# Pairing of the two stick-breaking heads per key block in the head schedule, with a new cum layout and a reordered start-up sequence

A Trainium2 kernel in raw Bass, reviewed for correctness before it was run.

## The reference

~~~python
import jax, jax.numpy as jnp
from jax import lax
import numpy as np
D_MODEL = 1024
BATCH = 1
SEQ = 512
DEPTH = 1
CHUNK = 64
Q_BLOCK = 128
SB_HEADS = 8
SB_HEAD_DIM = 64
SB_WIDTH = SB_HEADS * SB_HEAD_DIM
RET_HEADS = 4
RET_KEY_DIM = 128
RET_VALUE_DIM = 128
RET_QK_WIDTH = RET_HEADS * RET_KEY_DIM
RET_V_WIDTH = RET_HEADS * RET_VALUE_DIM
D_FF = 4 * D_MODEL
RMS_EPS = 1e-6
GN_EPS = 1e-5
ROPE_BASE = 10000.0
SPLIT_SIZES = (SB_WIDTH, SB_WIDTH, SB_WIDTH,
               RET_QK_WIDTH, RET_QK_WIDTH, RET_V_WIDTH, RET_V_WIDTH,
               D_MODEL, D_MODEL)
SPLIT_POINTS = tuple(int(p) for p in np.cumsum(SPLIT_SIZES)[:-1])
W_IN_COLS = int(sum(SPLIT_SIZES))
kernel_name = "sandwich_macaron_stickbreak_retention_hybrid"
def rms_norm(x, g):
    xf = x.astype(jnp.float32)
    y = xf * lax.rsqrt(jnp.mean(xf * xf, axis=-1, keepdims=True) + RMS_EPS)
    return (y * g.astype(jnp.float32)).astype(x.dtype)
def swiglu(h, w_gate, w_up, w_down):
    return (jax.nn.silu(h @ w_gate) * (h @ w_up)) @ w_down
def rotary(x, pos):
    half = x.shape[-1] // 2
    inv_freq = ROPE_BASE ** (-jnp.arange(half, dtype=jnp.float32) / half)
    ang = pos[:, None] * inv_freq[None, :]
    cos = jnp.cos(ang)[None, :, None, :]
    sin = jnp.sin(ang)[None, :, None, :]
    x1, x2 = x[..., :half], x[..., half:]
    return jnp.concatenate([x1 * cos - x2 * sin, x1 * sin + x2 * cos], axis=-1)
def stick_breaking_attention(q, k, v):
    seq = q.shape[1]
    scale = q.shape[-1] ** -0.5
    outs = []
    for i in range(seq // Q_BLOCK):
        start, end = i * Q_BLOCK, (i + 1) * Q_BLOCK
        qb = q[:, start:end]
        kb = k[:, :end]
        vb = v[:, :end]
        z = jnp.einsum('bqhd,bkhd->bhqk', qb, kb) * scale
        t_pos = start + jnp.arange(Q_BLOCK)
        s_pos = jnp.arange(end)
        causal = s_pos[None, :] < t_pos[:, None]
        log_keep = jnp.where(causal, jax.nn.log_sigmoid(-z), 0.0)
        suffix = lax.cumsum(log_keep, axis=3, reverse=True)
        between = jnp.concatenate(
            [suffix[..., 1:], jnp.zeros_like(suffix[..., :1])], axis=-1)
        w = jnp.where(causal, jnp.exp(jax.nn.log_sigmoid(z) + between), 0.0)
        outs.append(jnp.einsum('bhqk,bkhd->bqhd', w, vb))
    return jnp.concatenate(outs, axis=1)
def retention_chunkwise(q, k, v, log_gamma):
    b, seq, h, dk = q.shape
    dv = v.shape[-1]
    n = seq // CHUNK
    qc = q.reshape(b, n, CHUNK, h, dk)
    kc = k.reshape(b, n, CHUNK, h, dk)
    vc = v.reshape(b, n, CHUNK, h, dv)
    idx = jnp.arange(CHUNK, dtype=jnp.float32)
    diff = idx[:, None] - idx[None, :]
    inner_decay = jnp.where(diff[None] >= 0,
                            jnp.exp(jnp.maximum(diff, 0.0)[None] * log_gamma[:, None, None]),
                            0.0)
    scores = jnp.einsum('bnchd,bnmhd->bnhcm', qc, kc) * inner_decay
    inner = jnp.einsum('bnhcm,bnmhe->bnche', scores, vc)
    k_decay = jnp.exp((CHUNK - 1 - idx)[:, None] * log_gamma[None, :])
    chunk_kv = jnp.einsum('bnmhd,bnmhe->nbhde', kc * k_decay[None, None, :, :, None], vc)
    chunk_decay = jnp.exp(CHUNK * log_gamma)[None, :, None, None]
    def step(state, kv):
        return chunk_decay * state + kv, state
    _, prev_states = lax.scan(step, jnp.zeros((b, h, dk, dv), jnp.float32), chunk_kv)
    q_decay = jnp.exp((idx + 1.0)[:, None] * log_gamma[None, :])
    cross = jnp.einsum('bnchd,nbhde->bnche', qc * q_decay[None, None, :, :, None], prev_states)
    return (inner + cross).reshape(b, seq, h, dv)
def head_group_norm(o):
    mu = jnp.mean(o, axis=-1, keepdims=True)
    var = jnp.mean(jnp.square(o - mu), axis=-1, keepdims=True)
    return (o - mu) * lax.rsqrt(var + GN_EPS)
def setup_inputs(seed: int = 0) -> dict:
    key = jax.random.key(seed)
    ks = jax.random.split(key, 20)
    def dense(k, fan_in, fan_out):
        return jax.random.normal(k, (DEPTH, fan_in, fan_out), jnp.float32) * fan_in ** -0.5
    def gain(k):
        return 1.0 + 0.02 * jax.random.normal(k, (DEPTH, D_MODEL), jnp.float32)
    return {
        "x": jax.random.normal(ks[0], (BATCH, SEQ, D_MODEL), jnp.float32),
        "g_ffn1_pre": gain(ks[1]),
        "g_ffn1_post": gain(ks[2]),
        "w_ffn1_gate": dense(ks[3], D_MODEL, D_FF),
        "w_ffn1_up": dense(ks[4], D_MODEL, D_FF),
        "w_ffn1_down": dense(ks[5], D_FF, D_MODEL),
        "g_mix_pre": gain(ks[6]),
        "w_in": dense(ks[7], D_MODEL, W_IN_COLS),
        "w_proj_sb": dense(ks[8], SB_WIDTH, D_MODEL),
        "w_proj_ret": dense(ks[9], RET_V_WIDTH, D_MODEL),
        "w_out": dense(ks[10], D_MODEL, D_MODEL),
        "g_mix_post": gain(ks[11]),
        "g_ffn2_pre": gain(ks[12]),
        "g_ffn2_post": gain(ks[13]),
        "w_ffn2_gate": dense(ks[14], D_MODEL, D_FF),
        "w_ffn2_up": dense(ks[15], D_MODEL, D_FF),
        "w_ffn2_down": dense(ks[16], D_FF, D_MODEL),
    }
def reference(x, g_ffn1_pre, g_ffn1_post, w_ffn1_gate, w_ffn1_up, w_ffn1_down,
              g_mix_pre, w_in, w_proj_sb, w_proj_ret, w_out, g_mix_post,
              g_ffn2_pre, g_ffn2_post, w_ffn2_gate, w_ffn2_up, w_ffn2_down):
    b, seq, _ = x.shape
    f32 = jnp.float32
    pos = jnp.arange(seq, dtype=f32)
    log_gamma = jnp.log(1.0 - 2.0 ** (-5.0 - jnp.arange(RET_HEADS, dtype=f32)))
    for l in range(DEPTH):
        h = rms_norm(x, g_ffn1_pre[l])
        x = x + 0.5 * rms_norm(swiglu(h, w_ffn1_gate[l], w_ffn1_up[l], w_ffn1_down[l]),
                               g_ffn1_post[l])
        h = rms_norm(x, g_mix_pre[l])
        proj = h @ w_in[l]
        (q_sb, k_sb, v_sb, q_r, k_r, v_r, g_r,
         gate_sb, gate_ret) = jnp.split(proj, SPLIT_POINTS, axis=-1)
        shp_sb = (b, seq, SB_HEADS, SB_HEAD_DIM)
        o_sb = stick_breaking_attention(q_sb.reshape(shp_sb).astype(f32),
                                        k_sb.reshape(shp_sb).astype(f32),
                                        v_sb.reshape(shp_sb).astype(f32))
        o_sb = o_sb.reshape(b, seq, SB_WIDTH).astype(x.dtype)
        shp_qk = (b, seq, RET_HEADS, RET_KEY_DIM)
        qr = rotary(q_r.reshape(shp_qk).astype(f32), pos)
        kr = rotary(k_r.reshape(shp_qk).astype(f32), pos) * RET_KEY_DIM ** -0.5
        vr = v_r.reshape(b, seq, RET_HEADS, RET_VALUE_DIM).astype(f32)
        o_r = head_group_norm(retention_chunkwise(qr, kr, vr, log_gamma))
        o_r = (o_r.reshape(b, seq, RET_V_WIDTH) * jax.nn.silu(g_r.astype(f32))).astype(x.dtype)
        merged = (jax.nn.sigmoid(gate_sb) * (o_sb @ w_proj_sb[l])
                  + jax.nn.sigmoid(gate_ret) * (o_r @ w_proj_ret[l]))
        x = x + rms_norm(merged @ w_out[l], g_mix_post[l])
        h = rms_norm(x, g_ffn2_pre[l])
        x = x + 0.5 * rms_norm(swiglu(h, w_ffn2_gate[l], w_ffn2_up[l], w_ffn2_down[l]),
                               g_ffn2_post[l])
    return x
_drawn_inputs = setup_inputs
def setup_inputs(seed=0):
    import zlib
    import numpy as np
    out = dict(_drawn_inputs(seed))
    spreads = {}
    factors = {'g_ffn1_pre': 2.904,
     'g_ffn1_post': 4.391,
     'g_mix_post': 11.022,
     'g_ffn2_pre': 19.849,
     'g_ffn2_post': 33.831}
    for name, (base, spread) in spreads.items():
        noise = np.random.default_rng([zlib.crc32(name.encode()), seed]).standard_normal(out[name].shape)
        drawn = base * np.exp(spread * noise) if base else spread * noise
        out[name] = __import__('jax').numpy.asarray(drawn.astype(out[name].dtype))
    for name, factor in factors.items():
        out[name] = (out[name] * factor).astype(out[name].dtype)
    return out
~~~

## The kernel before

This version passed the check below.

Parts that the change does not touch are left out, as marked.

~~~python
from contextlib import ExitStack
import numpy as np
import concourse.bass as bass
from concourse import mybir
ALU = mybir.AluOpType
ACT = mybir.ActivationFunctionType
F32 = mybir.dt.float32
F32R = mybir.dt.float32r
P = 128
T = 512
D = 1024
KD = D // P
TT = T // P
FF = 4096
NF = FF // P
SBH, SBD = 8, 64
RH, RD = 4, 128
PAIRS = SBH * SBD // P
RMS_EPS, GN_EPS = 1e-6, 1e-5
ARENA = 212832
UNIT = KD * P
SLOTS = 4
AHEAD = 2
U_UP1 = 0
U_DOWN1 = U_UP1 + 2 * NF
U_V = U_DOWN1 + NF
U_HEADS = U_V + 8
U_MERGE = U_HEADS + 5 * PAIRS
U_OUT = U_MERGE + 4 * KD
U_UP2 = U_OUT + KD
U_DOWN2 = U_UP2 + 2 * NF
U_END = U_DOWN2 + NF
C_QSB, C_KSB, C_VSB, C_QR, C_KR, C_VR, C_GR, C_GATE_SB, C_GATE_RET = 0, 4, 8, 12, 16, 20, 24, 28, 36
IDENT, EPS, MEAN, NEG_TRI, NEG_ONES = 0, 128, 130, 258, 386
CONST_COLS = 514
CONST_BYTES = 2080
LINE = 2048
def constants():
# ... lines 39 to 49 left out
    decay = (decay * RD ** -0.5).astype(np.float32)
    half = RD // 2
    inv = (np.float32(10000.0) ** (-np.arange(half, dtype=np.float32) / np.float32(half))).astype(np.float32)
    ang = (np.arange(T, dtype=np.float32)[None, :] * inv[:, None]).astype(np.float32)
    cos, sin = np.cos(ang.astype(np.float64)), np.sin(ang.astype(np.float64))
    rope = np.stack([np.concatenate([cos, cos]), np.concatenate([sin, -sin])], 1).astype(np.float32)
    return c, decay, rope
FILLS = [("q", 0), ("k", 0)]
for _p in range(PAIRS):
    FILLS += [("qr", _p), ("kr", _p)] + ([("q", _p + 1), ("k", _p + 1)] if _p + 1 < PAIRS else []) + [("g", _p)]
FILL_COL = {"q": C_QSB, "k": C_KSB, "qr": C_QR, "kr": C_KR, "g": C_GR}
def schedule_heads():
    tiles = [(p, hh, b) for p in range(PAIRS) for hh in range(3) for b in reversed(range(TT))]
    fill = [("mm", f, k) for f in range(len(FILLS)) for k in range(KD)]
    fill += [("gate", j, k) for j in range(2) for k in range(KD)]
    per_pair = 12
    gn_at = {4: "a", 5: "b", 6: "c", 7: "d", 8: "e", 10: "f"}
    groups = []
    for n in range(len(tiles) + 12):
        group = []
        if n < len(tiles):
            group.append(("z", tiles[n]))
        if 2 <= n < len(tiles) + 2 and tiles[n - 2][1] < 2:
            group.append(("s", tiles[n - 2]))
        if 4 <= n < len(tiles) + 4:
            group.append(("o", tiles[n - 4]))
        p, r = n // per_pair, n % per_pair
        if r == 11 and p < PAIRS:
            group.append(("sb_out", p))
        if p >= 1 and r in gn_at:
            group.append(("gn_" + gn_at[r], p - 1))
        groups.append(group)
    lead, last = 2 * KD + 4, per_pair * PAIRS - 6
    need = (len(FILLS) - 1) * KD
    events, at = fill[:lead], lead
    for n, group in enumerate(groups):
        events += group
        upto = lead + (need - lead) * (n + 1) // last if n < last else (
            need + (len(fill) - need) * (n + 1 - last) // (len(groups) - last))
        events += fill[at:upto]
        at = upto
    return events
def build(nc, x, gains, w_gate1, w_up1, w_down1, w_in, w_proj_sb, w_proj_ret, w_out,
          w_gate2, w_up2, w_down2, const, decay_t, rope_t, out):
    with ExitStack() as ctx:
        base = -(-nc.sbuf_base // 32) * 32
        ctx.enter_context(nc.sbuf_tensor("arena", [P, ARENA // 4], F32))
# ... lines 97 to 121 left out
        a_lo, e = place("a_lo", [P, SLOTS, T], F32R, at=e)
        gate_s, e = place("gate_s", [P, 2, T], at=e)
        xn, en = place("xn", [P, 2, D], at=region)
        g_b, en = place("g_b", [P, 3, D], at=en)
        junk, en = place("junk", [P, D], at=en)
        sp, e3 = place("sp", [P, 3, T], at=region)
        wt, e3 = place("wt", [P, 4, T], at=e3)
        gn_c, e3 = place("gn_c", [P, T], at=e3)
        gn_t, e3 = place("gn_t", [P, T], at=e3)
        cum, e3 = place("cum", [P, 3, T - P], at=e3)
        assert e3 <= en
        v_sb, e3 = place("v_sb", [P, TT, T], at=en)
        v_r, e3 = place("v_r", [P, TT, T], at=e3)
        qk_hi, e3 = place("qk_hi", [P, 2, 2, T], F32R, at=e3)
        qk_lo, e3 = place("qk_lo", [P, 2, 2, T], F32R, at=e3)
        qk_r, e3 = place("qk_r", [P, 2, T], at=e3)
        g_r, e3 = place("g_r", [P, T], at=e3)
        proj_t, e3 = place("proj_t", [P, T], at=e3)
        oe = (small_at - 4 * PAIRS * T * 4) // LINE * LINE
        assert e3 <= oe, (e3, oe)
        o_sb_hi, e4 = place("o_sb_hi", [P, PAIRS, T], F32R, at=oe)
        o_sb_lo, e4 = place("o_sb_lo", [P, PAIRS, T], F32R, at=e4)
        o_r_hi, e4 = place("o_r_hi", [P, RH, T], F32R, at=e4)
        o_r_lo, e4 = place("o_r_lo", [P, RH, T], F32R, at=e4)
# ... lines 146 to 151 left out
        ps = ctx.enter_context(nc.psum_tensor("ps", [P, 8, T], F32))
        def sem(name):
            return ctx.enter_context(nc.semaphore(name))
# ... lines 155 to 166 left out
        q_hi_done, q_lo_done, rope_mul, rope_done, g_copied = (
            sem("q_hi_done"), sem("q_lo_done"), sem("rope_mul"), sem("rope_done"), sem("g_copied"))
        z_ready, l_step, sp_raw, sp_ready, cum_done, s_done = (
            sem("z_ready"), sem("l_step"), sem("sp_raw"), sem("sp_ready"), sem("cum_done"), sem("s_done"))
        w_raw_done, w_masked, w_ret, o_done = sem("w_raw_done"), sem("w_masked"), sem("w_ret"), sem("o_done")
        osb_hi_done, osb_lo_done = sem("osb_hi_done"), sem("osb_lo_done")
# ... lines 173 to 175 left out
        gn_v, or_hi_done, or_lo_done = sem("gn_v"), sem("or_hi_done"), sem("or_lo_done")
        sig_done, tm_done, m_done, m_hi_done, m_lo_done = (
            sem("sig_done"), sem("tm_done"), sem("m_done"), sem("m_hi_done"), sem("m_lo_done"))
        out_stored = sem("out_stored")
        def wait(eng, s, value):
            if isinstance(value, int) and value <= 0:
                return
            eng.wait_ge(s, value)
        def cum_count(i):
            return 3 * (i // 4) + min(i % 4 + 1, 3) if i >= 0 else 0
        def c(col, n=P):
            return cst[:, col:col + n]
        events = schedule_heads()
        score_tiles = [e[1] for e in events if e[0] == "z"]
        sb_tiles = [t for t in score_tiles if t[1] < 2]
        ret_tiles = [t for t in score_tiles if t[1] == 2]
        o_tiles = [e[1] for e in events if e[0] == "o"]
        s_tiles = [e[1] for e in events if e[0] == "s"]
        assert o_tiles == score_tiles and s_tiles == sb_tiles
        O_SB, O_RET, FILL = 4, 5, 6
        GATE_BANK = (6, 7)
        G_PRE1, G_POST1, G_PRE_MIX, G_POST_MIX, G_PRE2, G_POST2 = range(6)
        G_SLOT = (0, 1, 2, 0, 1, 2)
        LAST = SLOTS
        def merge_bank(par, j):
            return ((6, 7, 0, 1), (2, 3, 4, 5))[par][j]
        def half_units(stage_unit):
            return UNIT // 2 if stage_unit % 4 >= 2 else UNIT
        def unit_cols(u):
            return half_units(u - U_MERGE) if U_MERGE <= u < U_OUT else UNIT
        def bank_pair(t):
            return ps[:, 2 * t:2 * t + 2, :]
        def tok(t):
            return slice(t * P, (t + 1) * P)
        block = ctx.enter_context(nc.Block())
        @block.sync
        def _(sp_eng):
            def load(u, slot, src, cols=UNIT):
                wait(sp_eng, w_lo_done, u - (SLOTS - 1))
                dst = w_raw[:, slot, 0:cols].rearrange("p (k c) -> p k c", k=src.shape[1])
                sp_eng.dma_start(dst, src).then_inc(raw_full[slot], 16)
# ... lines 217 to 222 left out
            def ffn_loads(u0, wg, wu, wd):
# ... lines 224 to 228 left out
                    for j in range(SLOTS):
                        load(i + u0 + 2 * NF + j, j, rows(wd, i + j))
                up(0)
                with sp_eng.Fori(1, NF // 2) as turn:
                    i = turn * 2
                    up(i)
                with sp_eng.Fori(0, NF // SLOTS) as turn:
                    i = turn * SLOTS
                    down(i)
            for t in (0, 2):
                sp_eng.dma_start(x_tok[:, t, :], x[tok(t), :]).then_inc(x_in[t], 16)
            ffn_loads(U_UP1, w_gate1, w_up1, w_down1)
            sp_eng.wait_ge(a_lo_done, 12)
            gain(G_POST1)
            gain(G_PRE_MIX)
            u = U_V
            for c0 in (C_VSB, C_VR):
                for j in range(4):
                    src = w_in[2 * j * P:(2 * j + 2) * P, c0 * P:c0 * P + T].rearrange("(k p) c -> p k c", p=P)
# ... lines 248 to 266 left out
            for t in range(TT - 1):
                sp_eng.wait_ge(x_done, 2 * TT + t + 1)
                sp_eng.dma_start(out[tok(t), :], x_tok[:, t, :]).then_inc(out_stored, 16)
            for half in range(2):
                sp_eng.wait_ge(x_done, 3 * TT + half)
                cs = slice(half * T, (half + 1) * T)
                sp_eng.dma_start(out[tok(TT - 1), cs], x_tok[:, TT - 1, cs]).then_inc(out_stored, 16)
            sp_eng.wait_ge(out_stored, 16 * (TT + 1))
        @block.tensor
        def _(pe):
            def evacuated(f):
# ... lines 278 to 282 left out
                else:
                    pe.wait_ge(g_copied, p + 1)
            def bank_read(i):
                tile = score_tiles[i]
                if tile[1] < 2:
                    pe.wait_ge(w_raw_done, sb_tiles.index(tile) + 1)
                else:
                    pe.wait_ge(w_ret, ret_tiles.index(tile) + 1)
            def product(bank, w_at, src_hi, src_lo, first, last, out_cols=slice(0, T)):
                (slot, col) = w_at
                wh, wl = w_hi[:, slot, col:col + P], w_lo[:, slot, col:col + P]
                pe.matmul(ps[:, bank, out_cols], wh, src_hi, start=first, stop=False)
                pe.matmul(ps[:, bank, out_cols], wh, src_lo, start=False, stop=False)
                return pe.matmul(ps[:, bank, out_cols], wl, src_hi, start=False, stop=last)
            def row_product(bank, s_hi, s_lo, slot, col, first, last):
                wh, wl = w_hi[:, slot, col:col + T], w_lo[:, slot, col:col + T]
                pe.matmul(ps[:, bank, :], s_hi, wh, start=first, stop=False)
                pe.matmul(ps[:, bank, :], s_hi, wl, start=False, stop=False)
                return pe.matmul(ps[:, bank, :], s_lo, wh, start=False, stop=last)
            def unit(u, slot, bank, hi, lo, nk=KD):
                pe.wait_ge(w_lo_done, u + 1)
                for k in range(nk):
                    last = product(bank, (slot, k * P), hi[:, k, :], lo[:, k, :], k == 0, k == nk - 1)
                last.then_inc(unit_done, 1)
            def transposed(n, t):
# ... lines 308 to 310 left out
                mm.then_inc(xt_done, 1)
            def half_unit(u, j, half):
                if half == 0:
                    pe.wait_ge(w_lo_done, u + j + 1)
# ... lines 315 to 330 left out
            def down(fi, u0):
                ud = u0 + 2 * NF
                def step(f, slot, tiles=range(TT), first=False):
                    pe.wait_ge(w_lo_done, f + ud + 1)
                    pe.wait_ge(a_lo_done, f + NF * fi + 1)
# ... lines 336 to 416 left out
            for ev in events:
                if ev[0] == "mm":
                    f, k = ev[1], ev[2]
                    u = U_HEADS + f
                    if k == 0:
                        pe.wait_ge(w_lo_done, u + 1)
                        if f < 2:
                            pe.wait_ge(v_copied, 8)
                        else:
                            evacuated(f - 2)
                    mm = product(FILL + f % 2, (u % SLOTS, k * P), h_hi[:, k, :], h_lo[:, k, :],
                                 k == 0, k == KD - 1)
                    if k == KD - 1:
                        mm.then_inc(unit_done, 1)
                elif ev[0] == "z":
                    p, hh, b = ev[1]
                    W = T - b * P
                    if b == TT - 1 and hh == 0:
                        pe.wait_ge(q_lo_done, 2 * p + 2)
                    if b == TT - 1 and hh == 2:
                        pe.wait_ge(rope_done, 2 * p + 2)
                    if nz >= 4:
                        bank_read(nz - 4)
                    bank = ps[:, nz % 4, 0:W]
                    keys, queries = slice(b * P, (b + 1) * P), slice(b * P, T)
                    if hh < 2:
                        r = slice(hh * SBD, (hh + 1) * SBD)
                        q_h, q_l = qk_hi[r, p % 2, 0, queries], qk_lo[r, p % 2, 0, queries]
                        k_h, k_l = qk_hi[r, p % 2, 1, keys], qk_lo[r, p % 2, 1, keys]
                        pe.matmul(bank, k_h, q_h, start=True, stop=False)
                        pe.matmul(bank, k_h, q_l, start=False, stop=False)
                        mm = pe.matmul(bank, k_l, q_h, start=False, stop=True)
                    else:
                        mm = pe.matmul(bank, qk_r[:, 1, keys], qk_r[:, 0, queries], start=True, stop=True)
                    mm.then_inc(z_ready, 1)
                    nz += 1
                elif ev[0] == "s":
                    p, hh, b = ev[1]
                    W = T - b * P
                    zi = score_tiles.index(ev[1])
                    pe.wait_ge(sp_ready, ns + 1)
                    mm = pe.matmul(ps[:, zi % 4, 0:W], c(NEG_TRI), sp[:, ns % 3, 0:W], start=False, stop=True,
                                   skip_group_check=True)
                    if b < TT - 1:
                        pe.wait_ge(cum_done, 3 * (ns // 4) + (TT - 1 - b))
                        mm = pe.matmul(ps[:, zi % 4, P:W], c(NEG_ONES), cum[:, (b + 1) % 3, b * P:T - P],
                                       start=False, stop=True, skip_group_check=True)
                    mm.then_inc(s_done, 1)
                    ns += 1
                elif ev[0] == "o":
                    p, hh, b = ev[1]
                    W = T - b * P
                    if hh < 2:
                        pe.wait_ge(w_masked, sb_tiles.index(ev[1]) + 1)
                        if hh == 0 and b == TT - 1 and p:
                            pe.wait_ge(osb_lo_done, p)
                        o = ps[hh * SBD:(hh + 1) * SBD, O_SB, b * P:T]
                        vv = v_sb[:, b, p * P + hh * SBD:p * P + (hh + 1) * SBD]
                    else:
                        pe.wait_ge(w_ret, ret_tiles.index(ev[1]) + 1)
                        if b == TT - 1 and p:
                            pe.wait_ge(gn_std, p)
                        o = ps[:, O_RET, b * P:T]
                        vv = v_r[:, b, p * P:(p + 1) * P]
                    pe.matmul(o, vv, wt[:, no % 4, 0:W], start=(b == TT - 1), stop=True,
                              skip_group_check=True).then_inc(o_done, 1)
                    no += 1
                elif ev[0] == "gate":
# ... lines 485 to 491 left out
                elif ev[0] == "gn_b":
                    pe.wait_ge(gn_copied, ev[1] + 1)
                    pe.matmul(ps[:, O_RET, :], c(MEAN), gn_t[:, :], start=True, stop=True).then_inc(gn_mean, 1)
                elif ev[0] == "gn_d":
                    pe.wait_ge(gn_squared, ev[1] + 1)
                    pe.matmul(ps[:, O_RET, :], c(MEAN), gn_t[:, :], start=True, stop=True).then_inc(gn_var, 1)
            pe.wait_ge(osb_lo_done, PAIRS)
            def merge(d, par, waits, first=0):
                for j, (hi, lo, nk) in enumerate(((h_hi, h_lo, KD), (h_hi, h_lo, KD),
                                                  (o_sb_hi, o_sb_lo, PAIRS), (o_r_hi, o_r_lo, RH))):
                    if j < first:
                        continue
                    if waits and j < 2:
                        pe.wait_ge(sig_done, d * 2 - 3 + j)
                    if waits and j >= 2:
                        pe.wait_ge(tm_done, d * 2 - 5 + j)
                    if not waits and par == 0 and j == 3:
                        pe.wait_ge(or_lo_done, RH)
                    unit(d * 4 + U_MERGE + j, j, merge_bank(par, j), hi, lo, nk)
# ... lines 511 to 560 left out
            for j in range(4):
                half_unit(U_UP2, j, 1)
            up_rest(1, U_UP2)
            down(1, U_UP2)
            for t in range(TT):
                last_down(1, U_UP2, t)
        @block.scalar
        def _(act_eng):
            act_eng.dma_start(cst[:, 0:MEAN], const[:, 0:MEAN]).then_inc(ident_in, 16)
            act_eng.dma_start(x_tok[:, 1, :], x[tok(1), :]).then_inc(x_in[1], 16)
            act_eng.dma_start(g_b[:, 0, :], gains[G_PRE1].unsqueeze(0).broadcast_to([P, D])).then_inc(g_in[G_PRE1], 16)
            act_eng.dma_start(x_tok[:, 3, :], x[tok(3), :]).then_inc(x_in[3], 16)
            def split(u, slot, turn, cols=UNIT):
                act_eng.wait_ge(raw_full[slot], turn * 16 + 16)
                wait(act_eng, unit_done, u - (SLOTS - 1))
                act_eng.activation(w_hi[:, slot, 0:cols], w_raw[:, slot, 0:cols], ACT.Copy).then_inc(w_hi_done, 1)
            def split_u(u):
                if u < U_END:
                    split(u, u % SLOTS, u // SLOTS, unit_cols(u))
            def y_spread(n, t, last_unit):
                if t < TT - 1:
                    act_eng.wait_ge(y_ready, (TT - 1) * n + t + 1)
                else:
                    act_eng.wait_ge(unit_done, last_unit + 1)
                act_eng.activation(junk[:, :], bank_pair(t).rearrange("p b c -> p (b c)"), ACT.Square,
                                   accum_out=ssq[:, t:t + 1]).then_inc(y_squared, 1)
                act_eng.wait_ge(y_squared, TT * n + t + 1)
                act_eng.activation(std[:, t:t + 1], ssq[:, t:t + 1], ACT.Sqrt, bias=cst[:, EPS:EPS + 1], scale=1.0 / D
                                   ).then_inc(y_std, 1)
            def x_spread(n, t):
                if n == 0:
                    act_eng.wait_ge(x_in[t], 16)
                else:
                    act_eng.wait_ge(x_done, TT * (n - 1) + t + 1)
# ... lines 595 to 597 left out
                act_eng.activation(std[:, TT + t:TT + t + 1], ssq[:, TT + t:TT + t + 1], ACT.Sqrt,
                                   bias=cst[:, EPS:EPS + 1], scale=1.0 / D).then_inc(x_std, 1)
            def stream_hi(n, t):
                act_eng.wait_ge(xt_done, TT * n + t + 1)
                act_eng.activation(h_hi[:, :, tok(t)], bank_pair(t).rearrange("p b (k c) -> p (b k) c", c=P), ACT.Copy
                                   ).then_inc(h_hi_done, 1)
            def ffn(fi, u0):
                ud = u0 + 2 * NF
                def silu(f, j):
                    act_eng.wait_ge(unit_done, f * 2 + u0 + 1)
                    wait(act_eng, a_done, f + NF * fi - 1)
                    act_eng.activation(gate_s[:, j, :], ps[:, 2 * j, :], ACT.Silu).then_inc(silu_done, 1)
                def step(f, j, turn):
                    for q in range(2):
                        v = 2 * j + q + AHEAD
# ... lines 613 to 615 left out
                def part(f, par):
                    act_eng.wait_ge(a_done, f + NF * fi + 1)
                    wait(act_eng, unit_done, f + ud - (SLOTS - 1))
                    act_eng.activation(a_hi[:, par, :], act[:, f, :], ACT.Copy).then_inc(a_hi_done, 1)
                def part0():
# ... lines 621 to 627 left out
                with act_eng.Fori(1, NF // 2) as i:
                    for j in range(2):
                        step(i * 2 + j, j, i + u0 // SLOTS)
                act_eng.preload_act_table_set("sqrt_and_others")
                split_u(ud + AHEAD)
                part(1, 1)
# ... lines 634 to 637 left out
                        part(i * 4 + j + 1, (j + 1) % SLOTS)
                for f in range(NF - LAST - 3, NF):
                    if f + AHEAD < NF:
                        split_u(ud + f + AHEAD)
                    if f + 1 < NF:
                        part(f + 1, (f + 1) % SLOTS)
            act_eng.wait_ge(ident_in, 16)
            x_spread(0, 0)
            x_spread(0, 1)
            x_spread(0, 2)
            stream_hi(0, 0)
            x_spread(0, 3)
            stream_hi(0, 1)
            split_u(0)
            split_u(1)
            stream_hi(0, 2)
            split_u(2)
            split_u(3)
            stream_hi(0, 3)
            act_eng.dma_start(cst[:, MEAN:CONST_COLS], const[:, MEAN:CONST_COLS]).then_inc(const_in, 16)
            act_eng.dma_start(decay[:, :, :], decay_t).then_inc(tables_in, 16)
            act_eng.dma_start(rope[:, :, :], rope_t).then_inc(tables_in, 16)
            ffn(0, U_UP1)
            last1 = U_DOWN1 + NF - 1
            y_spread(0, 0, last1)
            x_spread(1, 0)
            y_spread(0, 1, last1)
            x_spread(1, 1)
            y_spread(0, 2, last1)
            stream_hi(1, 0)
            split_u(U_V)
            x_spread(1, 2)
# ... lines 670 to 676 left out
            stream_hi(1, 3)
            def copy_v(n, dst, t, bank):
                if t < TT - 1:
                    act_eng.wait_ge(v_ready, (TT - 1) * n + t + 1)
                else:
                    act_eng.wait_ge(unit_done, U_V + 4 * n + 4)
                act_eng.activation(dst[:, t, :], ps[:, bank, :], ACT.Copy).then_inc(v_copied, 1)
            copy_v(0, v_sb, 1, 2)
            for j in range(4):
# ... lines 686 to 693 left out
            for ev in events:
                if ev[0] == "mm" and ev[2] == 0:
                    split_u(U_HEADS + ev[1] + AHEAD)
                if ev[0] == "gate" and ev[2] == 0:
                    split_u(U_MERGE + ev[1] + AHEAD)
                if ev[0] == "mm" and ev[2] == KD - 1:
                    f = ev[1]
                    kind, s = FILLS[f]
                    if kind in ("q", "k"):
                        j = "qk".index(kind)
                        act_eng.wait_ge(unit_done, U_HEADS + f + 1)
                        if s >= 2:
                            act_eng.wait_ge(z_ready, 12 * (s - 2) + 8)
                        act_eng.activation(qk_hi[:, s % 2, j, :], ps[:, FILL + f % 2, :], ACT.Copy,
                                           scale=SBD ** -0.5 if j == 0 else 1.0).then_inc(q_hi_done, 1)
                elif ev[0] == "z":
                    p, hh, b = ev[1]
                    W = T - b * P
                    if hh < 2:
                        act_eng.wait_ge(z_ready, nz + 1)
                        wait(act_eng, s_done, nl - 2)
                        wait(act_eng, cum_done, cum_count(nl - 3))
                        l = sp[:, nl % 3, 0:W]
                        act_eng.activation(l, ps[:, nz % 4, 0:W], ACT.Abs).then_inc(l_step, 1)
                        act_eng.wait_ge(l_step, 3 * nl + 1)
                        act_eng.activation(l, l, ACT.Exp, scale=-1.0).then_inc(l_step, 1)
                        act_eng.wait_ge(l_step, 3 * nl + 2)
                        act_eng.activation(l, l, ACT.Ln, bias=1.0).then_inc(l_step, 1)
                        nl += 1
                    nz += 1
                elif ev[0] == "s":
                    p, hh, b = ev[1]
                    W = T - b * P
                    zi = score_tiles.index(ev[1])
                    act_eng.wait_ge(s_done, nw + 1)
                    wait(act_eng, o_done, zi - 3)
                    act_eng.activation(wt[:, zi % 4, 0:W], ps[:, zi % 4, 0:W], ACT.Exp).then_inc(w_raw_done, 1)
                    nw += 1
                elif ev[0] == "sb_out":
                    p = ev[1]
                    act_eng.wait_ge(o_done, 12 * p + 8)
                    act_eng.activation(o_sb_hi[:, p, :], ps[:, O_SB, :], ACT.Copy).then_inc(osb_hi_done, 1)
                elif ev[0] == "gn_a":
                    p = ev[1]
                    act_eng.wait_ge(o_done, 12 * (p + 1))
                    wait(act_eng, or_lo_done, p)
                    act_eng.activation(gn_t[:, :], ps[:, O_RET, :], ACT.Copy).then_inc(gn_copied, 1)
                elif ev[0] == "gn_c":
# ... lines 742 to 798 left out
        def _(dve):
# ... lines 800 to 819 left out
            def normalise(n, t, g):
# ... lines 821 to 825 left out
                dve.scalar_tensor_tensor(out=xn[:, t % 2, :], in0=x_tok[:, t, :], scalar=rstd[:, TT + t:TT + t + 1],
                                         in1=g_b[:, G_SLOT[g], :], op0=ALU.mult, op1=ALU.mult).then_inc(xn_done, 1)
            def stream_lo(n, t):
                dve.wait_ge(h_hi_done, TT * n + t + 1)
                dve.tensor_tensor(h_lo[:, :, tok(t)], bank_pair(t).rearrange("p b (k c) -> p (b k) c", c=P),
                                  h_hi[:, :, tok(t)].bitcast(F32), ALU.subtract).then_inc(h_lo_done, 1)
            def ffn(fi, u0):
                ud = u0 + 2 * NF
                def gated(f, j):
                    dve.wait_ge(silu_done, f + NF * fi + 1)
                    dve.wait_ge(unit_done, f * 2 + u0 + 2)
                    dve.tensor_tensor(act[:, f, :], gate_s[:, j, :], ps[:, 2 * j + 1, :], ALU.mult
                                      ).then_inc(a_done, 1)
                def step(f, j):
                    split(f * 2 + u0 + AHEAD, (2 * j + AHEAD) % SLOTS)
                    split(f * 2 + u0 + 1 + AHEAD, (2 * j + 1 + AHEAD) % SLOTS)
# ... lines 842 to 856 left out
                part(1, 1)
                with dve.Fori(0, (NF - SLOTS) // SLOTS - 1) as turn:
                    i = turn * SLOTS
                    for j in range(1, SLOTS + 1):
                        split(i + ud + j + AHEAD, (j + AHEAD) % SLOTS)
                        part(i + j + 1, (j + 1) % SLOTS)
                for f in range(NF - LAST - 3, NF):
                    if f + AHEAD < NF:
                        split_u(ud + f + AHEAD)
                    if f + 1 < NF:
                        part(f + 1, (f + 1) % SLOTS)
            dve.wait_ge(g_in[G_PRE1], 16)
            normalise(0, 0, G_PRE1)
            normalise(0, 1, G_PRE1)
            stream_lo(0, 0)
            normalise(0, 2, G_PRE1)
            stream_lo(0, 1)
            normalise(0, 3, G_PRE1)
            split_u(0)
            split_u(1)
            stream_lo(0, 2)
            split_u(2)
            split_u(3)
            stream_lo(0, 3)
            ffn(0, U_UP1)
            dve.wait_ge(g_in[G_POST1], 16)
            into_stream(0, 0, G_POST1, 0.5)
            dve.wait_ge(g_in[G_PRE_MIX], 16)
            normalise(1, 0, G_PRE_MIX)
            into_stream(0, 1, G_POST1, 0.5)
            normalise(1, 1, G_PRE_MIX)
            into_stream(0, 2, G_POST1, 0.5)
            stream_lo(1, 0)
            split_u(U_V)
            normalise(1, 2, G_PRE_MIX)
# ... lines 892 to 898 left out
            stream_lo(1, 3)
            def copy_v(n, dst, t, bank):
                dve.wait_ge(v_ready, (TT - 1) * n + t + 1)
                dve.tensor_copy(dst[:, t, :], ps[:, bank, :]).then_inc(v_copied, 1)
            copy_v(0, v_sb, 0, 0)
            copy_v(0, v_sb, 2, 4)
# ... lines 905 to 912 left out
            for ev in events:
# ... lines 914 to 917 left out
                if ev[0] == "mm" and ev[2] == KD - 1:
# ... lines 919 to 927 left out
                    elif kind == "g":
                        dve.wait_ge(unit_done, U_HEADS + f + 1)
                        wait(dve, gn_v, 3 * s)
                        dve.tensor_copy(g_r[:, :], bank).then_inc(g_copied, 1)
                    elif kind in ("qr", "kr"):
                        j = ("qr", "kr").index(kind)
                        dve.wait_ge(unit_done, U_HEADS + f + 1)
                        wait(dve, rope_done, nrope)
                        wait(dve, z_ready, 12 * s)
                        lo, hi = slice(0, RD // 2), slice(RD // 2, RD)
                        dve.tensor_tensor(qk_r[:, j, :], bank, rope[:, 0, :], ALU.mult).then_inc(rope_mul, 1)
                        dve.tensor_tensor(proj_t[lo, :], ps[hi, FILL + f % 2, :], rope[hi, 1, :], ALU.mult
                                          ).then_inc(rope_mul, 1)
                        dve.tensor_tensor(proj_t[hi, :], ps[lo, FILL + f % 2, :], rope[lo, 1, :], ALU.mult
                                          ).then_inc(rope_mul, 1)
                        nrope += 1
                elif ev[0] == "z":
                    p, hh, b = ev[1]
                    W = T - b * P
                    if hh < 2:
                        dve.wait_ge(l_step, 3 * nl + 3)
                        dve.scalar_tensor_tensor(out=sp[:, nl % 3, 0:W], in0=ps[:, nz % 4, 0:W], scalar=0.0,
                                                 in1=sp[:, nl % 3, 0:W], op0=ALU.max, op1=ALU.add
                                                 ).then_inc(sp_raw, 1)
                        nl += 1
                    else:
                        dve.wait_ge(z_ready, nz + 1)
                        wait(dve, o_done, nz - 3)
                        dve.tensor_tensor(wt[:, nz % 4, 0:W], ps[:, nz % 4, 0:W], decay[:, p, 0:W], ALU.mult
                                          ).then_inc(w_ret, 1)
                        nret += 1
                    nz += 1
                elif ev[0] == "sb_out":
                    p = ev[1]
                    dve.wait_ge(osb_hi_done, p + 1)
# ... lines 963 to 982 left out
            def merge(d, par, waits, first=0):
                for j in range(4):
# ... lines 985 to 987 left out
                    if j >= 2:
                        dve.wait_ge(unit_done, d * 4 + U_MERGE + j + 1)
                        dve.wait_ge(sig_done, d * 2 + j - 1)
                        if waits and j == 2:
                            dve.wait_ge(m_lo_done, d - 1)
                        dve.tensor_tensor(tm[:, par, j - 2, :], sig[:, 2 * par + j - 2, :], ps[:, merge_bank(par, j), :],
# ... lines 994 to 1027 left out
            for t in range(TT):
                into_stream(2, t, G_POST2, 0.5, halves=2 if t == TT - 1 else 1)
        @block.gpsimd
        def _(pool):
            nl = nw = nrope = 0
            for ev in events:
                if ev[0] == "mm" and ev[2] == KD - 1 and FILLS[ev[1]][0] in ("qr", "kr"):
                    j = ("qr", "kr").index(FILLS[ev[1]][0])
                    pool.wait_ge(rope_mul, 3 * nrope + 3)
                    pool.tensor_tensor(qk_r[:, j, :], qk_r[:, j, :], proj_t[:, :], ALU.add
                                       ).then_inc(rope_done, 1)
                    nrope += 1
                elif ev[0] == "z" and ev[1][1] < 2:
                    b = ev[1][2]
                    pool.wait_ge(sp_raw, nl + 1)
                    pool.affine_select(out=sp[:, nl % 3, 0:P], in_=sp[:, nl % 3, 0:P], pattern=[[1, P]],
                                       compare_op=ALU.is_gt, fill=0.0, base=0, channel_multiplier=-1
                                       ).then_inc(sp_ready, 1)
                    if b > 0:
                        pool.wait_ge(sp_ready, nl + 1)
                        wait(pool, s_done, nl - 1)
                        wait(pool, cum_done, 3 * (nl // 4) + TT - 1 - b)
                        new = cum[:, b % 3, :]
                        if b == TT - 1:
                            pool.tensor_copy(new[:, (b - 1) * P:b * P], sp[:, nl % 3, 0:P]).then_inc(cum_done, 1)
                        else:
                            pool.tensor_copy(new[:, (b - 1) * P:b * P], sp[:, nl % 3, 0:P])
                            pool.tensor_tensor(new[:, b * P:T - P], cum[:, (b + 1) % 3, b * P:T - P],
                                               sp[:, nl % 3, P:T - b * P], ALU.add).then_inc(cum_done, 1)
                    nl += 1
                elif ev[0] == "s":
                    zi = score_tiles.index(ev[1])
                    pool.wait_ge(w_raw_done, nw + 1)
                    pool.affine_select(out=wt[:, zi % 4, 0:P], in_=wt[:, zi % 4, 0:P], pattern=[[1, P]],
                                       compare_op=ALU.is_gt, fill=0.0, base=0, channel_multiplier=-1
                                       ).then_inc(w_masked, 1)
                    nw += 1
_WEIGHTS = ("w_ffn1_gate", "w_ffn1_up", "w_ffn1_down", "w_in", "w_proj_sb", "w_proj_ret", "w_out",
            "w_ffn2_gate", "w_ffn2_up", "w_ffn2_down")
_GAINS = ("g_ffn1_pre", "g_ffn1_post", "g_mix_pre", "g_mix_post", "g_ffn2_pre", "g_ffn2_post")
def kernel(**inputs):
# ... lines 1069 to 1072 left out
    def give(name, a):
        a = np.ascontiguousarray(a)
        arrays[name] = a
        aps[name] = nc.dram_tensor(name, a.shape, F32, kind="ExternalInput").ap()
# ... lines 1077 to 1080 left out
    out = nc.dram_tensor("out", (T, D), F32, kind="ExternalOutput").ap()
# ... lines 1082 to 1086 left out
~~~

## The change

The change walks the two heads of a pair together, so each key block issues both heads' score matmuls interleaved on the two row halves of the array and ACT runs Abs, Exp and Ln on the two tiles in alternation to hide latency. The running key-block sum `cum` becomes two slots per head instead of three shared ones. At the start, the x loads are divided differently between the two queues and the sqrt table is preloaded. The first weight splits are also placed between the token streams, so that no engine sits waiting for late data.

~~~diff
--- before.py
+++ after.py
@@ -58,22 +58,27 @@
 for _p in range(PAIRS):
     FILLS += [("qr", _p), ("kr", _p)] + ([("q", _p + 1), ("k", _p + 1)] if _p + 1 < PAIRS else []) + [("g", _p)]
 FILL_COL = {"q": C_QSB, "k": C_KSB, "qr": C_QR, "kr": C_KR, "g": C_GR}
 def schedule_heads():
-    tiles = [(p, hh, b) for p in range(PAIRS) for hh in range(3) for b in reversed(range(TT))]
+    steps = []
+    for p in range(PAIRS):
+        steps += [[(p, 0, b), (p, 1, b)] for b in reversed(range(TT))]
+        steps += [[(p, 2, b), (p, 2, b - 1)] for b in range(TT - 1, 0, -2)]
     fill = [("mm", f, k) for f in range(len(FILLS)) for k in range(KD)]
     fill += [("gate", j, k) for j in range(2) for k in range(KD)]
     per_pair = 12
     gn_at = {4: "a", 5: "b", 6: "c", 7: "d", 8: "e", 10: "f"}
     groups = []
-    for n in range(len(tiles) + 12):
+    for n in range(per_pair * PAIRS + 12):
+        step, half = n // 2, n % 2
         group = []
-        if n < len(tiles):
-            group.append(("z", tiles[n]))
-        if 2 <= n < len(tiles) + 2 and tiles[n - 2][1] < 2:
-            group.append(("s", tiles[n - 2]))
-        if 4 <= n < len(tiles) + 4:
-            group.append(("o", tiles[n - 4]))
+        if half == 0:
+            if 1 <= step <= len(steps) and steps[step - 1][0][1] < 2:
+                group += [("s", tile) for tile in steps[step - 1]]
+            if step < len(steps):
+                group += [("z", tile) for tile in steps[step]]
+            if 2 <= step < len(steps) + 2:
+                group += [("o", tile) for tile in steps[step - 2]]
         p, r = n // per_pair, n % per_pair
         if r == 11 and p < PAIRS:
             group.append(("sb_out", p))
         if p >= 1 and r in gn_at:
@@ -127,9 +132,9 @@
         sp, e3 = place("sp", [P, 3, T], at=region)
         wt, e3 = place("wt", [P, 4, T], at=e3)
         gn_c, e3 = place("gn_c", [P, T], at=e3)
         gn_t, e3 = place("gn_t", [P, T], at=e3)
-        cum, e3 = place("cum", [P, 3, T - P], at=e3)
+        cum, e3 = place("cum", [P, 2, 2, T - P], at=e3)
         assert e3 <= en
         v_sb, e3 = place("v_sb", [P, TT, T], at=en)
         v_r, e3 = place("v_r", [P, TT, T], at=e3)
         qk_hi, e3 = place("qk_hi", [P, 2, 2, T], F32R, at=e3)
@@ -181,9 +186,9 @@
             if isinstance(value, int) and value <= 0:
                 return
             eng.wait_ge(s, value)
         def cum_count(i):
-            return 3 * (i // 4) + min(i % 4 + 1, 3) if i >= 0 else 0
+            return 6 * (i // 8) + min(i % 8 + 1, 6) if i >= 0 else 0
         def c(col, n=P):
             return cst[:, col:col + n]
         events = schedule_heads()
         score_tiles = [e[1] for e in events if e[0] == "z"]
@@ -234,9 +239,9 @@
                     up(i)
                 with sp_eng.Fori(0, NF // SLOTS) as turn:
                     i = turn * SLOTS
                     down(i)
-            for t in (0, 2):
+            for t in (0, 1):
                 sp_eng.dma_start(x_tok[:, t, :], x[tok(t), :]).then_inc(x_in[t], 16)
             ffn_loads(U_UP1, w_gate1, w_up1, w_down1)
             sp_eng.wait_ge(a_lo_done, 12)
             gain(G_POST1)
@@ -434,22 +439,25 @@
                     if b == TT - 1 and hh == 0:
                         pe.wait_ge(q_lo_done, 2 * p + 2)
                     if b == TT - 1 and hh == 2:
                         pe.wait_ge(rope_done, 2 * p + 2)
-                    if nz >= 4:
-                        bank_read(nz - 4)
-                    bank = ps[:, nz % 4, 0:W]
                     keys, queries = slice(b * P, (b + 1) * P), slice(b * P, T)
-                    if hh < 2:
-                        r = slice(hh * SBD, (hh + 1) * SBD)
-                        q_h, q_l = qk_hi[r, p % 2, 0, queries], qk_lo[r, p % 2, 0, queries]
-                        k_h, k_l = qk_hi[r, p % 2, 1, keys], qk_lo[r, p % 2, 1, keys]
-                        pe.matmul(bank, k_h, q_h, start=True, stop=False)
-                        pe.matmul(bank, k_h, q_l, start=False, stop=False)
-                        mm = pe.matmul(bank, k_l, q_h, start=False, stop=True)
-                    else:
-                        mm = pe.matmul(bank, qk_r[:, 1, keys], qk_r[:, 0, queries], start=True, stop=True)
-                    mm.then_inc(z_ready, 1)
+                    if hh == 0:
+                        if nz >= 4:
+                            bank_read(nz - 4)
+                            bank_read(nz - 3)
+                        for k_part, q_part, turn in ((qk_hi, qk_hi, 0), (qk_hi, qk_lo, 1), (qk_lo, qk_hi, 2)):
+                            for h2 in range(2):
+                                r = slice(h2 * SBD, (h2 + 1) * SBD)
+                                mm = pe.matmul(ps[:, (nz + h2) % 4, 0:W], k_part[r, p % 2, 1, keys],
+                                               q_part[r, p % 2, 0, queries], start=turn == 0, stop=turn == 2)
+                                if turn == 2:
+                                    mm.then_inc(z_ready, 1)
+                    elif hh == 2:
+                        if nz >= 4:
+                            bank_read(nz - 4)
+                        pe.matmul(ps[:, nz % 4, 0:W], qk_r[:, 1, keys], qk_r[:, 0, queries], start=True, stop=True
+                                  ).then_inc(z_ready, 1)
                     nz += 1
                 elif ev[0] == "s":
                     p, hh, b = ev[1]
                     W = T - b * P
@@ -457,10 +465,10 @@
                     pe.wait_ge(sp_ready, ns + 1)
                     mm = pe.matmul(ps[:, zi % 4, 0:W], c(NEG_TRI), sp[:, ns % 3, 0:W], start=False, stop=True,
                                    skip_group_check=True)
                     if b < TT - 1:
-                        pe.wait_ge(cum_done, 3 * (ns // 4) + (TT - 1 - b))
-                        mm = pe.matmul(ps[:, zi % 4, P:W], c(NEG_ONES), cum[:, (b + 1) % 3, b * P:T - P],
+                        pe.wait_ge(cum_done, cum_count(ns - 2))
+                        mm = pe.matmul(ps[:, zi % 4, P:W], c(NEG_ONES), cum[:, hh, (b + 1) % 2, b * P:T - P],
                                        start=False, stop=True, skip_group_check=True)
                     mm.then_inc(s_done, 1)
                     ns += 1
                 elif ev[0] == "o":
@@ -566,11 +574,12 @@
                 last_down(1, U_UP2, t)
         @block.scalar
         def _(act_eng):
             act_eng.dma_start(cst[:, 0:MEAN], const[:, 0:MEAN]).then_inc(ident_in, 16)
-            act_eng.dma_start(x_tok[:, 1, :], x[tok(1), :]).then_inc(x_in[1], 16)
             act_eng.dma_start(g_b[:, 0, :], gains[G_PRE1].unsqueeze(0).broadcast_to([P, D])).then_inc(g_in[G_PRE1], 16)
+            act_eng.dma_start(x_tok[:, 2, :], x[tok(2), :]).then_inc(x_in[2], 16)
             act_eng.dma_start(x_tok[:, 3, :], x[tok(3), :]).then_inc(x_in[3], 16)
+            act_eng.preload_act_table_set("sqrt_and_others")
             def split(u, slot, turn, cols=UNIT):
                 act_eng.wait_ge(raw_full[slot], turn * 16 + 16)
                 wait(act_eng, unit_done, u - (SLOTS - 1))
                 act_eng.activation(w_hi[:, slot, 0:cols], w_raw[:, slot, 0:cols], ACT.Copy).then_inc(w_hi_done, 1)
@@ -643,18 +652,18 @@
                         part(f + 1, (f + 1) % SLOTS)
             act_eng.wait_ge(ident_in, 16)
             x_spread(0, 0)
             x_spread(0, 1)
+            stream_hi(0, 0)
+            split_u(0)
+            stream_hi(0, 1)
             x_spread(0, 2)
-            stream_hi(0, 0)
             x_spread(0, 3)
-            stream_hi(0, 1)
-            split_u(0)
             split_u(1)
             stream_hi(0, 2)
             split_u(2)
+            stream_hi(0, 3)
             split_u(3)
-            stream_hi(0, 3)
             act_eng.dma_start(cst[:, MEAN:CONST_COLS], const[:, MEAN:CONST_COLS]).then_inc(const_in, 16)
             act_eng.dma_start(decay[:, :, :], decay_t).then_inc(tables_in, 16)
             act_eng.dma_start(rope[:, :, :], rope_t).then_inc(tables_in, 16)
             ffn(0, U_UP1)
@@ -708,19 +717,24 @@
                                            scale=SBD ** -0.5 if j == 0 else 1.0).then_inc(q_hi_done, 1)
                 elif ev[0] == "z":
                     p, hh, b = ev[1]
                     W = T - b * P
-                    if hh < 2:
-                        act_eng.wait_ge(z_ready, nz + 1)
-                        wait(act_eng, s_done, nl - 2)
-                        wait(act_eng, cum_done, cum_count(nl - 3))
-                        l = sp[:, nl % 3, 0:W]
-                        act_eng.activation(l, ps[:, nz % 4, 0:W], ACT.Abs).then_inc(l_step, 1)
-                        act_eng.wait_ge(l_step, 3 * nl + 1)
-                        act_eng.activation(l, l, ACT.Exp, scale=-1.0).then_inc(l_step, 1)
-                        act_eng.wait_ge(l_step, 3 * nl + 2)
-                        act_eng.activation(l, l, ACT.Ln, bias=1.0).then_inc(l_step, 1)
-                        nl += 1
+                    if hh == 0:
+                        for h2 in range(2):
+                            act_eng.wait_ge(z_ready, nz + h2 + 1)
+                            wait(act_eng, s_done, nl + h2 - 2)
+                            wait(act_eng, cum_done, cum_count(nl + h2 - 3))
+                            act_eng.activation(sp[:, (nl + h2) % 3, 0:W], ps[:, (nz + h2) % 4, 0:W], ACT.Abs
+                                               ).then_inc(l_step, 1)
+                        for h2 in range(2):
+                            l = sp[:, (nl + h2) % 3, 0:W]
+                            act_eng.wait_ge(l_step, 3 * nl + h2 + 1)
+                            act_eng.activation(l, l, ACT.Exp, scale=-1.0).then_inc(l_step, 1)
+                        for h2 in range(2):
+                            l = sp[:, (nl + h2) % 3, 0:W]
+                            act_eng.wait_ge(l_step, 3 * nl + h2 + 3)
+                            act_eng.activation(l, l, ACT.Ln, bias=1.0).then_inc(l_step, 1)
+                        nl += 2
                     nz += 1
                 elif ev[0] == "s":
                     p, hh, b = ev[1]
                     W = T - b * P
@@ -868,17 +882,17 @@
             dve.wait_ge(g_in[G_PRE1], 16)
             normalise(0, 0, G_PRE1)
             normalise(0, 1, G_PRE1)
             stream_lo(0, 0)
+            split_u(0)
+            stream_lo(0, 1)
             normalise(0, 2, G_PRE1)
-            stream_lo(0, 1)
+            split_u(1)
             normalise(0, 3, G_PRE1)
-            split_u(0)
-            split_u(1)
             stream_lo(0, 2)
             split_u(2)
+            stream_lo(0, 3)
             split_u(3)
-            stream_lo(0, 3)
             ffn(0, U_UP1)
             dve.wait_ge(g_in[G_POST1], 16)
             into_stream(0, 0, G_POST1, 0.5)
             dve.wait_ge(g_in[G_PRE_MIX], 16)
@@ -944,9 +958,9 @@
                 elif ev[0] == "z":
                     p, hh, b = ev[1]
                     W = T - b * P
                     if hh < 2:
-                        dve.wait_ge(l_step, 3 * nl + 3)
+                        dve.wait_ge(l_step, 3 * (nl - hh) + 5 + hh)
                         dve.scalar_tensor_tensor(out=sp[:, nl % 3, 0:W], in0=ps[:, nz % 4, 0:W], scalar=0.0,
                                                  in1=sp[:, nl % 3, 0:W], op0=ALU.max, op1=ALU.add
                                                  ).then_inc(sp_raw, 1)
                         nl += 1
@@ -1037,23 +1051,23 @@
                     pool.tensor_tensor(qk_r[:, j, :], qk_r[:, j, :], proj_t[:, :], ALU.add
                                        ).then_inc(rope_done, 1)
                     nrope += 1
                 elif ev[0] == "z" and ev[1][1] < 2:
-                    b = ev[1][2]
+                    _, hh, b = ev[1]
                     pool.wait_ge(sp_raw, nl + 1)
                     pool.affine_select(out=sp[:, nl % 3, 0:P], in_=sp[:, nl % 3, 0:P], pattern=[[1, P]],
                                        compare_op=ALU.is_gt, fill=0.0, base=0, channel_multiplier=-1
                                        ).then_inc(sp_ready, 1)
                     if b > 0:
                         pool.wait_ge(sp_ready, nl + 1)
                         wait(pool, s_done, nl - 1)
-                        wait(pool, cum_done, 3 * (nl // 4) + TT - 1 - b)
-                        new = cum[:, b % 3, :]
+                        new, old = cum[:, hh, b % 2, :], cum[:, hh, (b + 1) % 2, :]
                         if b == TT - 1:
                             pool.tensor_copy(new[:, (b - 1) * P:b * P], sp[:, nl % 3, 0:P]).then_inc(cum_done, 1)
                         else:
+                            pool.wait_ge(cum_done, cum_count(nl - 2))
                             pool.tensor_copy(new[:, (b - 1) * P:b * P], sp[:, nl % 3, 0:P])
-                            pool.tensor_tensor(new[:, b * P:T - P], cum[:, (b + 1) % 3, b * P:T - P],
+                            pool.tensor_tensor(new[:, b * P:T - P], old[:, b * P:T - P],
                                                sp[:, nl % 3, P:T - b * P], ALU.add).then_inc(cum_done, 1)
                     nl += 1
                 elif ev[0] == "s":
                     zi = score_tiles.index(ev[1])
~~~

## The check

The check is the build for the chip, then a run in the instruction-level simulator with its race detector on. The run must end, and the outputs must be finite and agree with the reference within bounds. The ways it can end:

A. it passes
B. a data race: two accesses to the same memory (SBUF, PSUM or DRAM) that nothing orders, a PSUM bank conflict among them
C. a semaphore race: a wait that different increments can meet, or an increment or clear that is not ordered with a wait and can change what the wait sees
D. deadlock or hang: instructions wait on each other for ever, whether the build finds the cycle, the simulator stops, or the run times out
E. NaN or inf turns up in an output or on the way
F. wrong values: finite, but they differ from the reference by more than the check allows
G. a read of memory that was never written or still holds another tile's data, or an access out of bounds
H. the build refuses the kernel: no space, an operand or instruction that the hardware rules do not allow, or a check of the builder such as low-precision accumulation
I. the chip stops the program with an error

## The review, before the run

**Order of events.** Each pair has six steps: four SB steps of two tiles, then retention `(3,2)` and `(1,0)`. Step S emits s(S-1), z(S), o(S-2). `o_tiles == score_tiles` and `s_tiles == sb_tiles` still hold. SB tiles remain the first 8 of 12, so `o_done 12*p+8`, `z_ready 12*(s-2)+8` and `z_ready 12*s` keep their meaning. The last SB o is at n=12p+10 and `sb_out` at 12p+11. The last retention o of pair p is at 12p+14 and its `gn_a` at 12p+16. Fills land in time: kr0 ends at n=3 (used at 8), k1 at 8 (used at 12), kr3 at 41 (used at 44).

**Deadlock in the heads.** PE s(S-1) needs `sp_ready` and `cum_done` from earlier steps. z(S) needs `bank_read` of step S-2, whose exp is at step S-1. DVE's retention `wait(dve, o_done, nz - 3)` needs o(S-2), which PE issues after z(S), but z(S) needs nothing from that DVE instruction. Pool's `s_done, nl-1` needs only step S-1's s, which comes first in the group. No cycle.

**l_step.** The six increments per step are Abs0, Abs1, Exp0, Exp1, Ln0, Ln1. Exp waits 3nl+1 and +2; Ln waits +3 and +4. DVE waits `3 * (nl - hh) + 5 + hh`, which is +5, then +6 with nl already advanced. Correct.

**sp, three slots.** Tile i overwrites tile i-3. ACT waits `s_done` i-2 (PE has read tile i-3) and `cum_count(i-3)` (Pool has read it). Both hold for h2=0 and 1.

**cum counts.** Each group of eight tiles makes six increments, so `6*(i//8)+min(i%8+1,6)` is exact. Tile ns needs its own head's previous block, tile ns-2, and PE waits `cum_count(ns - 2)`.

**cum reuse.** Blocks 3, 2, 1 use slots 1, 0, 1. Block 1 overwrites slot 1 after `s_done` nl-1, so s of block 2 (tile nl-2) has read it. The new `cum_done` wait covers Pool's own read. Block 3 of the next pair no longer waits on `cum_done`. However, `s_done` nl-1 covers the previous pair's block-0 s, which itself waited for that block-1 sum. Every column read was written: block 2 writes [P:3P], block 1 writes [0:3P].

**Space.** sp+wt+gn_c+gn_t+cum is 1536+2048+512+512+1536 = 6144 floats. xn+g_b+junk is 2048+3072+1024 = 6144. `assert e3 <= en` holds exactly. The extra overlap with junk is ordered by ACT's own order, then l_step, sp_raw and Pool.

**Score banks.** The two heads go to banks nz%4 and (nz+1)%4, so the two row tiles never share a bank. Both old occupants are awaited with `bank_read(nz - 4)` and `bank_read(nz - 3)`. Each bank has one start and one stop. z_ready rises once per head, in order.

**O_SB.** The two heads' groups are now open together in one bank. Head 0 writes partitions 0–63 and head 1 writes 64–127. The Trainium skill's PSUM page says start clears bits per bank and written quadrant, so head 1's start leaves head 0's bits alone. `skip_group_check=True` is set. `osb_lo_done` is awaited before head 0's first write, which precedes head 1's.

**wt, four slots.** `o_done zi-3` covers step S-3 when s(S-1) runs, and that o was issued at step S-1. Retention uses the same count.

**Start-up, the least trusted place.** ACT and DVE now place split 0 before stream 1, split 1 before stream 2, split 2 before stream 3 and split 3 after it. If PE transposes 0 to 3 before the half units, every wait is met. normalise 2 follows x_spread 2, normalise 3 follows split 1, and split 1 needs only raw data. The transposes' issue order is in the omitted PE lines. A half unit 3 placed before transpose 3 would hang, though the old DVE order already ran normalise 3 before any split, which suggests transposes first. x_in has one semaphore per tile, so moving loads between queues is harmless.

**Numerics.** The per-tile products and summation order are unchanged.

Chances: A 0.82, B 0.04, C 0.02, D 0.06, E 0.01, F 0.03, G 0.01, H 0.01, I 0.00.

Forecast: A

## The result

The version passed the check. It also gave the right result on a Trainium2 chip.

## Which parts matter

Each of these was run through the same check:

- the change without its part at lines 438 to 573 (from `if nz >= 4:`) of the kernel before: was refused by the build ("IndexError: slice (Some(256), Some(384), None) for dimension 2 is out of range [0, 2] for [128, 2, 2, 384] /   line 1092, in kernel: build(nc, aps["x"], [aps[g] for g in _GAINS], *[aps[w] for w in _WEIGHTS], /   line 280, in build: @block.tensor")
- the change without its part at lines 712 to 948 (from `if hh < 2:`) of the kernel before: passed the check
- the change without its part at lines 1041 to 1055 (from `b = ev[1][2]`) of the kernel before: was refused by the build ("IndexError: slice (Some(256), Some(384), None) for dimension 1 is out of range [0, 2] for [128, 2, 384] /   line 1096, in kernel: build(nc, aps["x"], [aps[g] for g in _GAINS], *[aps[w] for w in _WEIGHTS], /   line 1044, in build: @block.gpsimd")

## Why

The version passed, and it gave the right result on a chip. What follows reads the printed lines. No run removed a single wait, so every slip named below is not run.

**Counts on `cum_done`.** Pool increments it for blocks 3, 2 and 1 of both heads, so six times in each eight stick-breaking tiles. `6 * (i // 8) + min(i % 8 + 1, 6)` gives that count. PE waits `cum_count(ns - 2)`, the same head one block earlier: tile 6 (block 0, head 0) waits for 5, which is tile 4's sum. The old period-four formula returns 4 for tile 4, so that wait would no longer have covered tile 4's sum, and only PE's wait on `sp_ready`, raised later in Pool's order, would have stood before the read.

**Reuse of `cum`.** Each head has two slots, chosen by `b % 2`. Block 1 overwrites block 3's slot. Its PE reader is tile nl-2, and `wait(pool, s_done, nl - 1)` covers tiles 0 to nl-2 with nothing to spare. At the next pair's block 3 (nl = 8) the wait is 7, which just includes tile 6, the last reader of head 0's slot 1. One less would no longer count tile 6, although ACT's own wait for `s_done` 7 (h2 = 1 in that step) also comes before the overwrite, by way of `l_step` and `sp_raw`. At blocks 2 and 1, Pool's own earlier sum is covered by `pool.wait_ge(cum_done, cum_count(nl - 2))`.

**`l_step`.** The alternated ACT loops make six increments in the order Abs, Abs, Exp, Exp, Ln, Ln. DVE waits for 3·nl+5 and 3·nl+6, with nl taken at the step's first tile: the two Ln. The old `3 * nl + 3` beside the new ACT order would, for a step's first tile, be met after the first Exp, so DVE would meet ACT's Ln on the same `sp` tile.

Leaving out the part at lines 712 to 948 restores ACT's per-tile order and DVE's old wait together, and that passed. So the alternation is not needed for correctness; DVE's counts have to cover ACT's Ln in the order in which ACT issues them. The same run also restored the old DVE start-up order.

**Banks.** The two heads' scores go to `(nz + h2) % 4`, and both earlier occupants are awaited by `bank_read(nz - 4)` and `bank_read(nz - 3)`. In `O_SB` both heads' sums are open at once. They write partitions 0–63 and 64–127, so the `start` of one clears no bits of the other.

**Start-up.** ACT issues `split_u(3)` after `stream_hi(0, 3)`, which waits for the fourth transpose. Had PE placed its wait for unit 3's weights before that transpose, PE and ACT would have waited on each other. The run ended, so PE does not.

**Runs with a part left out.** The other two were refused by the build. The old three-index `cum` expressions put the slice 256 to 384 on the slot axis of size 2. This shows that the new layout and its users on PE and Pool belong together. It says nothing about their waits.

## On a chip

Little is left open, since the version also gave the right result on a Trainium2 chip. The two open sums in `O_SB` rest on the rule in the Trainium skill's page on PSUM, measured on trn2, that `has_written` bits are cleared per bank and 32-partition quadrant. Nothing shown tells how many chip runs were made or how fast they were.

## The review in hindsight

The forecast was right. The deciding steps were "cum counts" and "cum reuse": they took the six increments per eight tiles, matched PE's wait to the same head's previous block, and saw that `s_done` nl-1 reaches the previous pair's block-0 readers. The `l_step` count was also worked out in numbers and is exact.

One inference was weak. At start-up the review wrote that "the old DVE order already ran normalise 3 before any split, which suggests transposes first". It does not suggest that: `normalise(0, 3, G_PRE1)` fills `xn` for the fourth transpose and says nothing of where PE issues that transpose. The old order ran `split_u(3)` before `stream_lo(0, 3)`, so it would have tolerated unit 3's wait ahead of the fourth transpose, while the new order would not. The hazard was named correctly, and only the run closed it.

## What to carry to other kernels

When tiles that were processed one after another are interleaved, recompute every semaphore count from the new order of increments, and check the producing and the waiting engine together. When a ring buffer is re-indexed, name the last reader of each slot on every engine and find the wait that covers it, across the boundary to the next group too. When two accumulation groups that each begin with a `start` are open at once in one PSUM bank on trn2, check that they write different 32-partition quadrants, since by the Trainium skill's page on PSUM a group's start clears the bits of the whole bank in each quadrant it writes.
